# A change to a kernel

A Trainium2 kernel in Tile. Each change is traced through the code before it is run; then its result is given, and at the end why.

## The inputs

From the reference program:

~~~python
D_MODEL = 1024
BATCH = 1
SEQ = 256
DEPTH = 1
GRID_W = 64
CTX_LEN = 256
N_HEADS = 4
D_KEY = D_MODEL // 2
D_VAL = D_MODEL
HEAD_K = D_KEY // N_HEADS
HEAD_V = D_VAL // N_HEADS
DECAY_RANK = 16
DECAY_TAU = 16.0
CHUNK = 64
D_CONV = D_MODEL
CONV_W = 3
D_FF = ((-(-8 * D_MODEL // 3)) + 255) // 256 * 256
EPS = 1e-6
IN_SPLITS = (D_KEY, D_KEY, D_VAL, D_VAL, 2 * DECAY_RANK, D_CONV, D_CONV, D_CONV, D_MODEL, D_MODEL)
N_IN = sum(IN_SPLITS)
Q_BLOCK = 128
D_FF_2 = 2816
FFN_RES_WEIGHT = 0.5
ADA_SUBLAYERS = 3
ADA_WIDTH = ADA_SUBLAYERS * 3 * D_MODEL
MLA_HEADS = 8
MLA_Q_RANK = 256
MLA_KV_RANK = 128
MLA_NOPE = 64
MLA_ROPE = 32
MLA_V = 64
ROPE_THETA = 10000.0
CA_HEADS = 8
CA_HEAD_DIM = 64
CA_LEFT_CHUNKS = 8
CA_BAND = CA_LEFT_CHUNKS + 1
MAX_REL_DIST = 256
CA_WIDTH = CA_HEADS * CA_HEAD_DIM
MLA_OUT_WIDTH = MLA_HEADS * MLA_V
W_IN_COLS = MLA_Q_RANK + MLA_KV_RANK + MLA_ROPE + 3 * CA_WIDTH + 2 * D_MODEL
NEG_INF = -1e30
_drawn_inputs = setup_inputs
def setup_inputs(seed=0):
    out = dict(first_inputs(seed))
    for name, value in second_inputs(seed + 1).items():
        if name != "x":
            out[name + "_2"] = value
    return out
def setup_inputs(seed=0):
    import zlib
    import numpy as np
    out = dict(_drawn_inputs(seed))
    spreads = {}
    factors = {'ctx': 2.909,
     'c_ctx': 4.092,
     'b_ada': 4.261,
     'g_mix': 6.292,
     'w_dec_up': 3.168,
     'b_dec': 38.377,
     'g_head': 64.0,
     'g_ffn': 29.118,
     'g_final': 2.794,
     'mla_q_norm_2': 8.0,
     'mla_kv_norm_2': 3.252,
     'rel_bias_2': 4.617,
     'ffn2_norm_2': 3.999}
    for name, (base, spread) in spreads.items():
        noise = np.random.default_rng([zlib.crc32(name.encode()), seed]).standard_normal(out[name].shape)
        drawn = base * np.exp(spread * noise) if base else spread * noise
        out[name] = __import__('jax').numpy.asarray(drawn.astype(out[name].dtype))
    for name, factor in factors.items():
        out[name] = (out[name] * factor).astype(out[name].dtype)
    return out
~~~

## The kernel

This version passes the check below. Parts that the changes do not touch are left out, as marked.

~~~python
from contextlib import ExitStack
import numpy as np
import concourse.bass as bass
import concourse.tile as tile
from concourse import mybir
from concourse.masks import make_identity
from concourse._compat import with_exitstack
F32 = mybir.dt.float32
F32R = mybir.dt.float32r
BF16 = mybir.dt.bfloat16
I32 = mybir.dt.int32
U8 = mybir.dt.uint8
AF = mybir.ActivationFunctionType
ALU = mybir.AluOpType
ENG = mybir.EngineType
PSUM = bass.MemoryType.PSUM
P = 128
D = 1024
KT = 8
T = 256
NB = 2
F = 2816
FT = F // P
EPS = 1e-6
NPAGES = 14
RECENT = 16
SPARE = 8
HALVES = (slice(0, 512), slice(512, D))
LOOK = 2
AGE = 5
HF = 3
NEG = -1e30
QUEUE = ("f0", "f0", "f0", "f0", "f1", "f1", "gt1", "gt1", "gt2", "gt2", "f1", "f1", "g1", "g1",
         "m2", "m2", "m2", "m2", "g2", "g2", "f2", "f2", "f2", "f2", "g3", "g3")
POINTS = ("v0 v1 v2 v3 cv2 cv3 gb0 gb1 co1 g0 g1 f0i2 f0i4 f0i6 f0i8 f0i10 f0o1 f0o4 "
          "f1i2 f1i4 f1i6 f1i8 f1i10 f1o2 f2i3 f2i5").split()
C_Q, C_K, C_V, C_G, C_DD, C_CB, C_CC, C_CH, C_GA, C_GB = (
    0, 512, 1024, 2048, 3072, 3104, 4128, 5152, 6176, 7200)
C2_LAT, C2_CQ, C2_CK, C2_CV, C2_GA, C2_GB = 0, 416, 928, 1440, 1952, 2976
R_C, R_CC, R_C2, R_GMIX, R_BADA, R_GFFN, R_END = 0, 8, 16, 24, 32, 48, 56
R_ADA, R_WCONV, R_BDEC, R_QN, R_KVN, R_N1, R_MIXN, R_N2, R_END2 = 0, 64, 88, 96, 98, 99, 107, 115, 123
def flat(ap):
    return ap.rearrange("p a b -> p (a b)")
class Buf:
    def __init__(self, ap, page, off, size):
        self.ap, self.page, self.off, self.size = ap, page, off, size
class Page:
    def __init__(self, tile_, kind):
        self.tile, self.kind = tile_, kind
        self.free = [(8, 0, -1000)]
    def take(self, size, piece):
        z, off, stamp = piece
        self.free.remove(piece)
        while z > size:
            z //= 2
            self.free.append((z, off + z, stamp))
        return off
    def give(self, off, size, stamp):
        while size < 8:
            mate = next((f for f in self.free if f[0] == size and f[1] == off ^ size), None)
            if mate is None:
                break
            self.free.remove(mate)
            off &= ~size
            size *= 2
            stamp = max(stamp, mate[2])
        self.free.append((size, off, stamp))
class Arena:
    def __init__(self, pool, n):
        self.pool, self.n, self.open, self.clock, self.spare = pool, n, [], 0, 0
    def get(self, *dims, dt=F32):
        n = 1
        for d in dims:
            n *= d
        size = 1
        while size * 256 < n:
            size *= 2
        self.clock += 1
        found = [(self.clock - p[2] < RECENT, p[0], p[2], i) for i, pg in enumerate(self.open)
                 if pg.kind == dt for p in pg.free if p[0] >= size]
        best = min(found, default=None)
        if best is None or (best[0] and len(self.open) < self.n - self.spare):
            assert len(self.open) < self.n, "arena is full"
            pg = Page(self.pool.tile([P, 2048], dt, tag="page", name="page"), dt)
            self.open.append(pg)
            piece = pg.free[0]
        else:
            pg = self.open[best[3]]
            piece = next(p for p in pg.free if p[0] == best[1] and p[2] == best[2])
        off = pg.take(size, piece)
        ap = pg.tile[:, off * 256:off * 256 + n]
        if len(dims) == 2:
            ap = ap.rearrange("p (a b) -> p a b", a=dims[0])
        elif len(dims) == 3:
            ap = ap.rearrange("p (a b c) -> p a b c", a=dims[0], b=dims[1])
        return Buf(ap, pg, off, size)
    def put(self, *bufs):
        for b in bufs:
            b.page.give(b.off, b.size, self.clock)
            if b.page.free[0][0] == 8:
                self.open.remove(b.page)
def f_(ap):
    return ap.bitcast(F32)
@with_exitstack
def kernel_body(ctx: ExitStack, tc: tile.TileContext, I: dict, out: bass.AP):
    nc = tc.nc
    V, S, G, TE, SP = nc.vector, nc.scalar, nc.gpsimd, nc.tensor, nc.sync
    const = ctx.enter_context(tc.tile_pool(name="const", bufs=1))
    wrp = ctx.enter_context(tc.tile_pool(name="wrp", bufs=3))
    whp = ctx.enter_context(tc.tile_pool(name="whp", bufs=4))
    wlp = ctx.enter_context(tc.tile_pool(name="wlp", bufs=4))
    pgp = ctx.enter_context(tc.tile_pool(name="pgp", bufs=NPAGES))
    smp = ctx.enter_context(tc.tile_pool(name="smp", bufs=24))
    pa = ctx.enter_context(tc.tile_pool(name="pa", bufs=5, space=PSUM))
    pt = ctx.enter_context(tc.tile_pool(name="pt", bufs=3, space=PSUM))
    ar = Arena(pgp, NPAGES)
    def acc_bank():
        return pa.tile([P, 512], F32, tag="a", name="a")
    def tmp_bank():
        return pt.tile([P, 512], F32, tag="t", name="t")
    def small(n):
        return smp.tile([P, 16], F32, tag="s", name="s")[:, :n]
    ident = const.tile([P, P], F32, tag="ident", name="ident")
    make_identity(nc, ident)
    ones = const.tile([P, P], F32, tag="ones", name="ones")
    V.memset(ones, 1.0)
    mhalf = const.tile([P, 16], F32, tag="mhalf", name="mhalf")
    V.memset(mhalf, -0.5)
    sel = const.tile([P, 2], F32, tag="sel", name="sel")
    V.tensor_reduce(sel, ident.rearrange("p (g m) -> p m g", g=4)[:, 0:2, :],
                    axis=mybir.AxisListType.X, op=ALU.add)
    def rows(tile_, r0, src, eng=S):
        eng.dma_start(tile_[r0:r0 + src.shape[0], :], src)
    rows1b, rows2b = ar.get(P), ar.get(P)
    rows1, rows2 = rows1b.ap, rows2b.ap
    x_in = {}
    def load_tokens(m):
        for t in range(NB):
            x_in[m, t] = ar.get(D)
            SP.dma_start(x_in[m, t].ap, I[("x", "ctx")[m]][t * P:(t + 1) * P, :])
    raws = {}
    def load_raws(q):
        for which in (1, 0):
            c0 = (1 - which) * D + q * 256
            raws[which, q] = b = ar.get(KT, 256)
            SP.dma_start(b.ap, I["w_ada"][:, c0:c0 + 256].rearrange("(k p) c -> p k c", p=P))
    wdec = ar.get(2, 512)
    ev = ar.get(512)
    G.memset(wdec.ap, 0.0)
    load_tokens(0)
    rows(rows1, R_C, I["c"])
    rows(rows1, R_CC, I["c_ctx"])
    rows(rows1, R_C2, I["c_2"])
    rows(rows1, R_GMIX, I["g_mix"])
    rows(rows1, R_BADA, I["b_ada"][0:16, :])
    rows(rows1, R_GFFN, I["g_ffn"])
    load_raws(0)
    v1 = const.tile([P, R_END], F32, tag="v1", name="v1")
    v2 = const.tile([P, R_END2], F32, tag="v2", name="v2")
    ps = tmp_bank()
    TE.transpose(ps[:, :R_END], rows1[:R_END, :], ident[:R_END, :R_END])
    V.tensor_copy(v1, ps[:, :R_END])
    def vcol2(r, n=1):
        return v2[:, r:r + n]
    cs1 = const.tile([P, KT, 32], F32, tag="cs1", name="cs1")
    V.memset(cs1, 0.0)
    S.activation(cs1[:, :, 0:1], v1[:, R_C:R_C + 8].unsqueeze(2), AF.Silu)
    S.activation(cs1[:, :, 1:2], v1[:, R_CC:R_CC + 8].unsqueeze(2), AF.Silu)
    cs2 = const.tile([P, KT], F32, tag="cs2", name="cs2")
    S.activation(cs2, v1[:, R_C2:R_C2 + 8], AF.Silu)
    def vcol(r, n=1):
        return v1[:, r:r + n]
    def rstd_of(ss, n, inv):
        ms = small(n)
        V.tensor_scalar(ms, ss, inv, EPS, op0=ALU.mult, op1=ALU.add)
        r = small(n)
        G.tensor_tensor(r, ms, mhalf[:, :n], op=ALU.pow)
        return r
    def normed(src):
        xn = ar.get(D)
        ss = small(1)
        S.activation(xn.ap, src, AF.Square, accum_out=ss)
        r = rstd_of(ss, 1, 1.0 / D)
        V.tensor_scalar(xn.ap[:, :512], src[:, :512], r, None, op0=ALU.mult)
        S.activation(xn.ap[:, 512:], src[:, 512:], AF.Copy, scale=r)
        return xn
    class Act:
        def __init__(self, nk):
            self.h, self.l = ar.get(nk, T, dt=F32R), ar.get(nk, T, dt=F32R)
            self.H, self.L = self.h.ap, self.l.ap
        def drop(self):
            ar.put(self.h, self.l)
        def hs(self, k, sl):
            return self.H[:, k, sl]
        def ls(self, k, sl):
            return self.L[:, k, sl]
    TS = [slice(0, P), slice(P, 2 * P)]
    ALLT = slice(0, T)
    def norm_mod_T(src, t, AB, act):
        xn = normed(src)
        for g in range(2):
# ... lines 202 to 229 left out
        ar.put(xn)
    def split_T(src, t, act):
        nk = src.shape[1] // P
        for g in range(0, nk, 4):
            n = min(4, nk - g)
            ps = tmp_bank().rearrange("p (a b) -> p a b", a=4)
            for j in range(n):
                TE.transpose(ps[:, j, :], src[:, (g + j) * P:(g + j + 1) * P], ident)
            kk = slice(g, g + n)
            S.copy(act.H[:, kk, TS[t]], ps[:, :n, :])
            V.tensor_sub(act.L[:, kk, TS[t]], ps[:, :n, :], f_(act.H[:, kk, TS[t]]))
    plan, made, taken = [], [], [0]
    class Slab:
        def __init__(self, w, r0, nk, c0, n):
            raw = wrp.tile([P, 2048], F32, tag="raw", name="raw")[:, :nk * n]
            SP.dma_start(raw.rearrange("p (k c) -> p k c", k=nk),
                         I[w][r0:r0 + nk * P, c0:c0 + n].rearrange("(k p) c -> p k c", p=P))
            self.raw, self.k0, self.nk = raw, r0 // P, nk
        def split(self):
            raw, nk = self.raw, self.nk
            n = raw.shape[1]
            hi = whp.tile([P, 2048], F32R, tag="hi", name="hi")[:, :n]
            S.copy(hi, raw)
            lo = wlp.tile([P, 2048], F32R, tag="lo", name="lo")[:, :n]
            V.tensor_sub(lo, raw, f_(hi))
            self.H = hi.rearrange("p (k c) -> p k c", k=nk)
            self.L = lo.rearrange("p (k c) -> p k c", k=nk)
    def ahead(n):
        while len(made) < min(len(plan), n):
            made.append(Slab(*plan[len(made)]))
            made[-1].split()
    def take(*spec):
        i = taken[0]
        assert plan[i] == spec, (plan[i], spec)
        ahead(i + 1 + LOOK)
        taken[0] += 1
        s, made[i] = made[i], None
        return s
    def plan_tok(w, c0, n):
        plan.extend((w, r, 4, c0, n) for r in (0, 512))
    def plan_out(w, nk):
        plan.extend((w, i * 2 * P, 2, 0, D) for i in range(nk // 2))
    def plan_ffn(w1, w2):
        for r in (0, 512):
            plan.extend((w1, r, 4, c, 512) for c in (0, F))
        for p in range(2, FT // 2):
            plan.extend((w1, 0, KT, c + p * 256, 256) for c in (0, F))
        plan_out(w2, FT)
# ... lines 278 to 305 left out
    def mm_tok(ps, act, k, t, slab, kk, cs, start, stop):
        xh, xl = act.hs(k, TS[t]), act.ls(k, TS[t])
        wh, wl = slab.H[:, kk, cs], slab.L[:, kk, cs]
        TE.matmul(ps, lhsT=xh, rhs=wh, start=start, stop=False)
        TE.matmul(ps, lhsT=xh, rhs=wl, start=False, stop=False)
        TE.matmul(ps, lhsT=xl, rhs=wh, start=False, stop=stop)
    def mm_col(ps, act, k, slab, kk, cs, start, stop):
        xh, xl = act.hs(k, ALLT), act.ls(k, ALLT)
        wh, wl = slab.H[:, kk, cs], slab.L[:, kk, cs]
        TE.matmul(ps, lhsT=wh, rhs=xh, start=start, stop=False)
        TE.matmul(ps, lhsT=wh, rhs=xl, start=False, stop=False)
        TE.matmul(ps, lhsT=wl, rhs=xh, start=False, stop=stop)
    def proj_cols(act, w, c0, m):
        slab = take(w, 0, KT, c0, m * P)
        ps = acc_bank().rearrange("p (a b) -> p a b", a=2)
        for i in range(m):
            for k in range(KT):
                mm_col(ps[:, i, :], act, k, slab, k, slice(i * P, (i + 1) * P),
                       start=(i == 0 and k == 0), stop=(i == m - 1 and k == KT - 1))
        return ps
    def proj_tok_slab(pss, act, w, r0, c0, n):
        s = take(w, r0, 4, c0, n)
        for kk in range(4):
            for t in range(NB):
                k = s.k0 + kk
                mm_tok(pss[t][:, :n], act, k, t, s, kk, slice(0, n), k == 0, k == KT - 1)
    def proj_tok(act, w, c0, n):
        pss = [acc_bank() for _ in range(NB)]
        for r in (0, 512):
            proj_tok_slab(pss, act, w, r, c0, n)
        return pss
# ... lines 337 to 340 left out
        def go(s, t, halves=HALVES):
            for kk in range(2):
                k = s.k0 + kk
                act, ka = act_of(k)
                for cs in halves:
                    mm_tok(pss[t][cs.start // 512], act, ka, t, s, kk, cs, k == 0, k == nk - 1)
# ... lines 347 to 368 left out
    def ada_acc(w, c0, cs):
        acc = ar.get(512)
        for half in range(2):
            rb = ar.get(4, 512)
            raw = rb.ap
            r0 = half * 512
            SP.dma_start(raw, w[r0:r0 + 512, c0:c0 + 512].rearrange("(k p) c -> p k c", p=P))
            for kk in range(4):
                k = half * 4 + kk
                if k == 0:
                    V.tensor_scalar(acc.ap, raw[:, kk, :], cs[:, k:k + 1], None, op0=ALU.mult)
                else:
                    V.scalar_tensor_tensor(acc.ap, raw[:, kk, :], cs[:, k:k + 1], acc.ap,
                                           op0=ALU.mult, op1=ALU.add)
            ar.put(rb)
        return acc
    cs1v = const.tile([P, KT], F32, tag="cs1v", name="cs1v")
    S.activation(cs1v, v1[:, R_C:R_C + 8], AF.Silu)
    def ada_gate(w, b, c0, cs, half, gate_of, scale):
        acc = ada_acc(w, c0 + half * 512, cs)
        brow = ar.get(512)
        r = (c0 + half * 512) // P
        SP.dma_start(brow.ap[0:1, :], b[r:r + 4, :].rearrange("(o r) c -> o (r c)", o=1))
        V.tensor_add(acc.ap[0:1, :], acc.ap[0:1, :], brow.ap[0:1, :])
        ar.put(brow)
        dst = gate_of()
        def rest():
            ps = tmp_bank()
            TE.matmul(ps, lhsT=ones, rhs=acc.ap, start=True, stop=True)
            S.activation(dst.ap[:, half * 512:half * 512 + 512], ps, AF.Copy, scale=scale)
            ar.put(acc)
        return rest
    def ada_vec(w, c0, cs, half, AB, which, bcol, gcol):
        acc = ada_acc(w, c0 + half * 512, cs)
        def rest():
            ps = tmp_bank()
            for j in range(4):
                TE.matmul(ps[:, j:j + 1], lhsT=acc.ap[:, j * P:(j + 1) * P], rhs=ones[:, 0:1],
                          start=True, stop=True)
            hs = slice(half * 4, half * 4 + 4)
            if which == 1:
                V.tensor_add(AB[:, 1, hs], ps[:, 0:4], bcol[:, hs])
            else:
                tmp = small(4)
                V.tensor_add(tmp, ps[:, 0:4], bcol[:, hs])
                V.scalar_tensor_tensor(AB[:, 0, hs], tmp, 1.0, gcol[:, hs],
                                       op0=ALU.add, op1=ALU.mult)
            ar.put(acc)
        return rest
    def ab_tile(i):
        return const.tile([P, 2, KT], F32, tag=f"ab{i}", name=f"ab{i}")
    jobs = []
    jobs = {}
    def vec_jobs(name, w, c_sh, c_sc, cs, AB, b_sh, b_sc, gcol):
        jobs[name] = []
        for half in range(2):
            jobs[name].append(lambda half=half: ada_vec(w, c_sh, cs, half, AB, 1, b_sh, None))
            jobs[name].append(lambda half=half: ada_vec(w, c_sc, cs, half, AB, 0, b_sc, gcol))
    gate = {}
    def gate_jobs(name, w, b, c0, cs, scale):
        def gate_of():
            if name not in gate:
                gate[name] = ar.get(D)
            return gate[name]
        jobs[name] = [lambda half=half: ada_gate(w, b, c0, cs, half, gate_of, scale)
                      for half in range(2)]
    pending, clock = [], [0]
    def flush(age=0):
        while pending and clock[0] - pending[0][0] >= age:
            pending.pop(0)[1]()
    queue = list(QUEUE)
    def made_all(*names):
        assert not pending and not any(jobs[n] for n in names)
    def at(point, age=2):
        clock[0] += age
        flush(AGE)
        for _ in range(POINTS.count(point)):
            if queue:
                pending.append((clock[0], jobs[queue.pop(0)].pop(0)()))
    AB_f0, AB_f1, AB_m2, AB_f2 = (ab_tile(i) for i in range(4))
    wa, wa2, b1, b2 = I["w_ada"], I["w_ada_2"], I["b_ada"], I["b_ada_2"]
# ... lines 450 to 461 left out
    AB1 = [const.tile([P, 2, KT], F32, tag=f"abs{m}", name=f"abs{m}") for m in range(2)]
    xT = [ar.get(KT, T), ar.get(KT, T)]
    def start_norm(m):
        for t in range(NB):
            x, junk = x_in[m, t].ap, flat(xT[m].ap)[:, t * D:(t + 1) * D]
            ss = small(1)
            S.activation(junk, x, AF.Square, accum_out=ss)
            r = rstd_of(ss, 1, 1.0 / D)
            V.tensor_scalar(x, x, r, None, op0=ALU.mult)
    def start_transpose(m):
        for t in range(NB):
            for g in range(2):
                ps = tmp_bank().rearrange("p (a b) -> p a b", a=4)
                for j in range(4):
                    k = 4 * g + j
                    TE.transpose(ps[:, j, :], x_in[m, t].ap[:, k * P:(k + 1) * P], ident)
                (V.tensor_copy if g else S.copy)(xT[m].ap[:, 4 * g:4 * g + 4, TS[t]], ps)
            ar.put(x_in[m, t])
    def start_gemv(q):
        ps = acc_bank()
        for i, which in enumerate((1, 0)):
            rb = raws[which, q]
            for s in range(2):
                for g in range(4):
                    TE.matmul(ps[32 * g:32 * g + 32, i * 256:i * 256 + 256],
                              lhsT=cs1[:, 4 * s + g, :], rhs=rb.ap[:, 4 * s + g, :],
                              start=(s == 0), stop=(s == 1), tile_position=(0, 32 * g))
            ar.put(rb)
        S.copy(ev.ap, ps)
    def start_ab(q):
        hs = slice(q * 2, q * 2 + 2)
        pv = tmp_bank()[:, 0:8].rearrange("p (a b) -> p a b", a=4)
        for j in range(4):
            TE.matmul(pv[:, j, :], lhsT=ev.ap[:, j * P:(j + 1) * P], rhs=sel,
                      start=True, stop=True)
        for m in range(2):
            V.tensor_add(AB1[m][:, 1, hs], pv[:, 0:2, m], vcol(R_BADA + 2 * q, 2))
            tmp = small(2)
            V.tensor_add(tmp, pv[:, 2:4, m], vcol(R_BADA + 8 + 2 * q, 2))
            V.scalar_tensor_tensor(AB1[m][:, 0, hs], tmp, 1.0, vcol(R_GMIX + 2 * q, 2),
                                   op0=ALU.add, op1=ALU.mult)
    def start_modulate(q, ms=(0, 1)):
        for m in ms:
            for k in (2 * q, 2 * q + 1):
                S.activation(hT[m].H[:, k, :], xT[m].ap[:, k, :], AF.Identity,
                             bias=AB1[m][:, 1, k:k + 1], scale=AB1[m][:, 0, k:k + 1])
                V.tensor_scalar(xT[m].ap[:, k, :], xT[m].ap[:, k, :], AB1[m][:, 0, k:k + 1],
                                AB1[m][:, 1, k:k + 1], op0=ALU.mult, op1=ALU.add)
                V.tensor_sub(hT[m].L[:, k, :], xT[m].ap[:, k, :], f_(hT[m].H[:, k, :]))
    def late_loads():
        rows(rows2, R_ADA, I["b_ada"][24:40, :], SP)
        for i in range(3):
            rows(rows2, R_ADA + 16 + 16 * i, I["b_ada_2"][24 * i:24 * i + 16, :], SP)
        rows(rows2, R_WCONV, I["w_conv"], SP)
        rows(rows2, R_BDEC, I["b_dec"], SP)
        rows(rows2, R_QN, I["mla_q_norm_2"], SP)
        rows(rows2, R_KVN, I["mla_kv_norm_2"], SP)
        rows(rows2, R_N1, I["ffn1_norm_2"], SP)
        rows(rows2, R_MIXN, I["mix_norm_2"], SP)
        rows(rows2, R_N2, I["ffn2_norm_2"], SP)
        SP.dma_start(wdd.ap, I["w_in"][:, C_DD:C_DD + 32].rearrange("(k p) c -> p k c", p=P))
        for g in range(4):
            for d in range(2):
                r0 = 32 * g + 16 * d
                SP.dma_start(wdec.ap[r0:r0 + 16, d, :], I["w_dec_up"][d])
    with tc.manual_schedule(engines={ENG.PE, ENG.Activation, ENG.DVE}):
        slabs = []
        def load_k(q):
            if q:
                load_raws(q)
            slabs.append(Slab("w_in", q * 256, 2, C_K, 512))
        load_k(0)
        load_tokens(1)
# ... lines 535 to 537 left out
        def k_tile(k, ms=(0, 1)):
            w = slabs[k // 2]
            for m in ms:
                for i, (wp, xp) in enumerate(((w.H, hT[m].H), (w.H, hT[m].L), (w.L, hT[m].H))):
                    for h in range(4):
                        TE.matmul(psk[h][:, m, :], lhsT=wp[:, k % 2, h * P:(h + 1) * P],
                                  rhs=xp[:, k, :], start=(k == 0 and m == 0 and i == 0),
                                  stop=(k == KT - 1 and m == 1 and i == 2))
# ... lines 546 to 550 left out
        hT = [Act(KT), Act(KT)]
# ... lines 552 to 577 left out
        ahead(2)
        wdd = ar.get(KT, 32)
        late_loads()
        k_tile(5, (1,))
# ... lines 582 to 584 left out
    for h in range(4):
        S.copy(kT[1].ap[:, h, :], psk[h][:, 1, :])
        V.tensor_copy(kT[0].ap[:, h, :], psk[h][:, 0, :])
    psd = acc_bank().rearrange("p (a b) -> p a b", a=2)
    for s in range(2):
        for mi, m in enumerate((1, 0)):
            for part in range(2):
                for g in range(4):
                    k = 4 * s + g
                    src = (hT[m].hs if part == 0 else hT[m].ls)(k, ALLT)
                    TE.matmul(psd[32 * g:32 * g + 32, mi, :], lhsT=wdd.ap[:, k, :], rhs=f_(src),
                              start=(s == 0 and mi == 0 and part == 0),
                              stop=(s == 1 and mi == 1 and part == 1),
                              tile_position=(0, 32 * g))
    ps = tmp_bank()
    TE.transpose(ps[:, :R_END2], rows2[:R_END2, :], ident[:R_END2, :R_END2])
    V.tensor_copy(v2, ps[:, :R_END2])
    ar.put(rows1b, rows2b, ev)
    ddT = ar.get(2, T)
    V.tensor_copy(ddT.ap, psd)
    ar.put(wdd)
    ar.put(*xT)
    ar.spare = SPARE
    msk = const.tile([P, 2, NB, P], U8, tag="msk", name="msk")
    mf = ar.get(2, P)
    G.memset(mf.ap, 1.0)
    G.affine_select(out=mf.ap[:, 0, :], in_=mf.ap[:, 0, :], compare_op=ALU.is_ge, fill=0.0,
                    base=0, pattern=[[1, P]], channel_multiplier=-1)
    G.affine_select(out=mf.ap[:, 1, :], in_=mf.ap[:, 1, :], compare_op=ALU.is_ge, fill=0.0,
                    base=0, pattern=[[-1, P]], channel_multiplier=1)
    G.memset(mf.ap[0:64, :, 64:128], 0.0)
    G.memset(mf.ap[64:128, :, 0:64], 0.0)
    for d in range(2):
        G.tensor_copy(msk[:, d], mf.ap[:, d:d + 1, :].to_broadcast([P, NB, P]))
    ar.put(mf)
    rst = []
    for d in range(2):
        b = ar.get(4, 64)
        G.memset(b.ap, 1.0)
        G.memset(b.ap[:, :, 63 * d:63 * d + 1], 0.0)
        rst.append(b)
    zero = const.tile([P, 512], BF16, tag="zero", name="zero")
    G.memset(zero, 0.0)
    onesr = ar.get(T)
    G.memset(onesr.ap, 1.0)
    vt = [ar.get(NB, D), ar.get(NB, D)]
    oss = const.tile([P, 8], F32, tag="oss", name="oss")
    ITAU = 1.0 / 16.0
    laT, kdc, S0, head = {}, {}, {}, {}
    def hcols(h):
        return slice(h * T, (h + 1) * T)
    def gla_decay(hs):
        tms = {}
        with tc.manual_schedule(engines={mybir.EngineType.Activation}):
            gla_decay_(hs, tms)
    def gla_decay_(hs, tms):
        for h in hs:
            for d in range(2):
                psz = tmp_bank()
                TE.matmul(psz, lhsT=wdec.ap[:, d, h * P:(h + 1) * P], rhs=flat(ddT.ap),
                          start=True, stop=True)
                bd = vcol2(R_BDEC + d * 4 + h)
                tm, mn = ar.get(512), ar.get(512)
                S.activation(tm.ap, psz, AF.Abs, bias=bd)
                V.tensor_scalar(mn.ap, psz, bd, 0.0, op0=ALU.add, op1=ALU.min)
                S.activation(tm.ap, tm.ap, AF.Exp, scale=-1.0)
                tms[d, h] = tm, mn
        for tm, _ in tms.values():
            S.activation(tm.ap, tm.ap, AF.Ln, bias=1.0)
        for (d, h), (tm, mn) in tms.items():
            laT[d, h], E = ar.get(T), ar.get(T)
            V.tensor_sub(laT[d, h].ap, mn.ap[:, T:], tm.ap[:, T:])
            V.tensor_sub(tm.ap[:, :T], mn.ap[:, :T], tm.ap[:, :T])
            lc = tm.ap
            if d == 0:
                V.memset(E.ap[:, T - 1:T], 0.0)
                V.tensor_tensor_scan(E.ap[:, T - 2::-1], onesr.ap[:, 1:], lc[:, T - 1:0:-1],
                                     0.0, op0=ALU.mult, op1=ALU.add)
            else:
                V.memset(E.ap[:, 0:1], 0.0)
                V.tensor_tensor_scan(E.ap[:, 1:], onesr.ap[:, 1:], lc[:, :T - 1],
                                     0.0, op0=ALU.mult, op1=ALU.add)
            S.activation(E.ap, E.ap, AF.Exp, scale=ITAU)
            V.tensor_mul(E.ap, E.ap, kT[1].ap[:, h, :])
            kdc[d, h] = E
            ar.put(tm, mn)
    def gla_context(h):
        ps = tmp_bank().rearrange("p (a b) -> p a b", a=4)
        for d in range(2):
            for t in range(NB):
                TE.transpose(ps[:, 2 * d + t, :], kdc[d, h].ap[:, TS[t]], ident)
        kc = ar.get(4, P)
        S.copy(kc.ap, ps)
        ps = tmp_bank().rearrange("p (a b) -> p a b", a=2)
        for d in range(2):
            ar.put(kdc[d, h])
# ... lines 681 to 712 left out
    def gla_scores(h):
# ... lines 714 to 721 left out
        TE.matmul(psf, lhsT=zero[:, :P], rhs=zero, start=True, stop=False)
        pss = psf.rearrange("p (d a b) -> p d a b", d=2, a=2)
        for d in range(2):
            e1, e2 = flat(g[d][0].ap), flat(g[d][1].ap)
            for t in range(NB):
                for c in range(4):
                    j0, c0 = 32 * c, 64 * (c // 2)
                    i0, i1 = (c0, c0 + 64) if c % 2 == d else (j0, j0 + 32)
                    TE.matmul(pss[j0:j0 + 32, d, t, i0:i1],
                              lhsT=e2[:, t * P + j0:t * P + j0 + 32],
                              rhs=e1[:, t * P + i0:t * P + i1],
                              start=False, stop=(d == 1 and t == 1), tile_position=(0, j0))
        g["sm"] = sm = ar.get(2, NB, P)
        G.memset(sm.ap, 0.0)
        V.copy_predicated(sm.ap, msk, pss)
        V.tensor_add(sm.ap[:, 0], sm.ap[:, 0], sm.ap[:, 1])
        for d in range(2):
            ar.put(*g[d][:3])
    def gla_states(h):
        g = head[h]
        g["St"] = {}
        for d in range(2):
            order = (0, 1, 2, 3) if d == 0 else (3, 2, 1, 0)
            st = {order[0]: S0[d, h]}
            bank = None
            for i in range(3):
                n = order[i]
                o = 64 * (n % 2)
                if i % 2 == 0:
                    bank = tmp_bank().rearrange("p (a b) -> p a b", a=2)
                TE.matmul(bank[:, i % 2, :], lhsT=g["kds"].ap[o:o + 64, 2 * d + n // 2, :],
                          rhs=vt[0].ap[o:o + 64, n // 2, hcols(h)], start=True, stop=True)
                st[order[i + 1]] = ar.get(T)
                V.scalar_tensor_tensor(st[order[i + 1]].ap, st[n].ap, g[d][4][:, n:n + 1],
                                       bank[:, i % 2, :], op0=ALU.mult, op1=ALU.add)
            g["St"][d] = st
        ar.put(g["kds"])
    def gla_outputs(h):
        g = head[h]
        for t in range(NB):
            po = tmp_bank()[:, 0:T]
            TE.matmul(po, lhsT=g["sm"].ap[:, 0, t, :], rhs=vt[0].ap[:, t, hcols(h)],
                      start=True, stop=False)
            for d in range(2):
                for i in range(2):
                    n = 2 * t + i
                    TE.matmul(po[64 * i:64 * i + 64, :], lhsT=g[d][3].ap[:, n, :],
                              rhs=g["St"][d][n].ap, start=False, stop=(d == 1))
            S.copy(o_all.ap[:, t, hcols(h)], po)
            junk = ar.get(T)
            S.activation(junk.ap, po, AF.Square, accum_out=oss[:, t * 4 + h:t * 4 + h + 1])
            ar.put(junk)
        ar.put(g["sm"], g[0][3], g[1][3], *g["St"][0].values(), *g["St"][1].values())
    for c in range(2):
        pss = [acc_bank() for _ in range(4)]
        for r in (0, 512):
            s = take("w_in", r, 4, C_V + c * 512, 512)
            at(f"v{2 * c + r // 512}")
            for kk in range(4):
                k = s.k0 + kk
                for i in range(4):
                    m, t = (1, i) if i < 2 else (0, i - 2)
                    mm_tok(pss[i], hT[m], k, t, s, kk, slice(0, 512), k == 0, k == KT - 1)
                if kk == 1 and c == 1:
                    gla_context(r // 512)
            if r == 0:
                gla_decay((2 * c, 2 * c + 1))
        for i in range(4):
            m, t = (1, i) if i < 2 else (0, i - 2)
            (S.copy if i % 2 else V.tensor_copy)(vt[m].ap[:, t, c * 512:c * 512 + 512], pss[i])
    ar.put(wdec, ddT, onesr)
    hT[1].drop()
    hx = hT[0]
    qT = ar.get(4, T)
    for j in range(2):
        ps = proj_cols(hx, "w_in", C_Q + j * 256, 2)
        gla_context(2 + j)
        S.activation(qT.ap[:, 2 * j:2 * j + 2, :], ps, AF.Copy, scale=float(P) ** -0.5)
    ar.put(kT[1], vt[1])
    o_all = ar.get(NB, D)
    side = []
    stages = (gla_factors, gla_scores, gla_states, gla_outputs)
    for i in range(2 * 4 + 3):
        for j, st in reversed(list(enumerate(stages))):
            if (i - j) % 2 == 0 and 0 <= (i - j) // 2 < 4:
                side.append(lambda st=st, h=(i - j) // 2: st(h))
    def step():
        if side:
            side.pop(0)()
# ... lines 811 to 850 left out
    def conv_done(t, pss):
        for c in range(2):
            cs = slice(c * 512, c * 512 + 512)
            V.tensor_mul(yc.ap[:, t, cs], yc.ap[:, t, cs], pss[c])
# ... lines 855 to 887 left out
    def gla_done(t, pss):
        for c in range(2):
            cs = slice(c * 512, c * 512 + 512)
            V.tensor_mul(sga.ap[:, t, cs], sga.ap[:, t, cs], pss[c])
            V.tensor_add(sga.ap[:, t, cs], sga.ap[:, t, cs], yc.ap[:, t, cs])
        split_T(sga.ap[:, t, :], t, mg)
# ... lines 894 to 897 left out
    def residual(t, pss, gate):
        tmp = ar.get(D)
        for c in range(2):
            cs = slice(c * 512, c * 512 + 512)
            V.tensor_mul(tmp.ap[:, cs], pss[c], gate.ap[:, cs])
            V.tensor_add(xr[t][:, cs], xr[t][:, cs], tmp.ap[:, cs])
        ar.put(tmp)
# ... lines 905 to 909 left out
    def mix_done(t, pss):
        made_all("f0", "gt1")
        residual(t, pss, gate["gt1"])
        if t == 0:
            state["h"] = Act(KT)
        norm_mod_T(xr[t], t, AB_f0, state["h"])
# ... lines 916 to 918 left out
    def ffn(h, w1, w2, done, name):
        m = [[ar.get(2, T, dt=F32R), ar.get(2, T, dt=F32R)] for _ in range(FT // 2)]
        class M:
            def __init__(self, hb, lb):
                self.H, self.L = hb.ap, lb.ap
            def hs(self, k, sl):
                return self.H[:, k, sl]
            def ls(self, k, sl):
                return self.L[:, k, sl]
        ms = [M(a, b) for a, b in m]
# ... lines 929 to 966 left out
    def ffn0_done(t, pss):
        made_all("f1", "gt2")
        residual(t, pss, gate["gt2"])
        junk = ar.get(D)
        ss = small(1)
        S.activation(junk.ap, xr[t], AF.Square, accum_out=ss)
        ar.put(junk)
        r = rstd_of(ss, 1, 1.0 / D)
        V.scalar_tensor_tensor(xr[t], xr[t], r, gfb.ap, op0=ALU.mult, op1=ALU.mult)
        if t == 0:
            state["h"] = Act(KT)
        norm_mod_T(xr[t], t, AB_f1, state["h"])
    ffn(state["h"], "w_ffn_in", "w_ffn_out", ffn0_done, "f0")
    ar.put(gate["gt2"], gfb)
    def ffn1_done(t, pss):
        made_all("m2", "g1")
        residual(t, pss, gate["g1"])
        if t == 0:
            state["h"] = Act(KT)
        norm_mod_T(xr[t], t, AB_m2, state["h"])
# ... lines 987 to 989 left out
    posi = const.tile([P, NB], I32, tag="posi", name="posi")
    SP.dma_start(posi, I["positions_2"].rearrange("o (b p) -> p (o b)", p=P))
    invf = const.tile([P, 16], F32, tag="invf", name="invf")
# ... lines 993 to 995 left out
    rot = const.tile([P, 3, NB, 16], F32, tag="rot", name="rot")
# ... lines 997 to 999 left out
    MAGIC = 12582912.0
# ... lines 1001 to 1008 left out
    S.activation(cos_, ang, AF.Sin, scale=0.5)
# ... lines 1010 to 1014 left out
    kpe = const.tile([P, NB, 32], F32, tag="kpe", name="kpe")
    sl_l, sl_v = [None, None], [None, None]
    def rope(dst, src, t, nh, shape):
        c = cos_[:, t:t + 1, :].to_broadcast([P, nh, 16])
        s = sin_[:, t:t + 1, :].to_broadcast([P, nh, 16])
        tm = ar.get(4, nh, 16)
        x1, x2 = src[:, :, 0:16], src[:, :, 16:32]
        V.tensor_mul(tm.ap[:, 0], x1, c)
        V.tensor_mul(tm.ap[:, 1], x2, s)
        V.tensor_mul(tm.ap[:, 2], x1, s)
        V.tensor_mul(tm.ap[:, 3], x2, c)
        V.tensor_sub(dst[:, :, 0:16], tm.ap[:, 0], tm.ap[:, 1])
        V.tensor_add(dst[:, :, 16:32], tm.ap[:, 2], tm.ap[:, 3])
        ar.put(tm)
    for t in range(NB):
        psl, psv = acc_bank(), acc_bank()
        for half in range(2):
# ... lines 1032 to 1050 left out
        ps = tmp_bank().rearrange("p (a b) -> p a b", a=4)
# ... lines 1052 to 1085 left out
        for src, dst in ((qc, qmT), (kc, kmT)):
# ... lines 1087 to 1097 left out
    def rel_bias_tile(h):
        b = ar.get(T)
        SP.dma_start(b.ap, bass.AP(I["rel_bias_2"].tensor, h * 513 + 129, [[1, P], [1, T]]))
        G.memset(b.ap[0:64, 0:64], NEG)
        return b
# ... lines 1103 to 1105 left out
    banks = {}
# ... lines 1107 to 1115 left out
        ps = tmp_bank()
# ... lines 1117 to 1136 left out
    def att_transpose(a):
        ps = tmp_bank()
        for i in range(3):
            TE.transpose(ps[:, i * P:(i + 1) * P], a["s"].ap[:, i * P:(i + 1) * P], ident)
        ar.put(a["s"])
        a["pT"] = ar.get(384)
        S.copy(a["pT"].ap, ps[:, :384])
# ... lines 1144 to 1146 left out
        j, r0 = h // 2, 64 * (h % 2)
# ... lines 1148 to 1196 left out
    def branch(w, act, done):
        slabs = [take(w, 0, 4, c * 512, 512) for c in range(2)]
        for t in range(NB):
            for c in range(2):
                ps = acc_bank()
                for k in range(4):
                    mm_tok(ps, act, k, t, slabs[c], k, slice(0, 512), k == 0, k == 3)
                done(t, c, ps)
    def b_done(t, c, ps):
        v = sig[1].ap[:, t, c * 512:c * 512 + 512]
        V.tensor_mul(v, v, ps)
    def a_done(t, c, ps):
        cs = slice(c * 512, c * 512 + 512)
        v = sig[0].ap[:, t, cs]
        V.tensor_mul(v, v, ps)
        V.tensor_add(v, v, sig[1].ap[:, t, cs])
        if c == 1:
            split_T(sig[0].ap[:, t, :], t, mg2)
# ... lines 1215 to 1219 left out
    def mix2_done(t, pss):
        made_all("f2", "g2")
        residual(t, pss, gate["g2"])
        if t == 0:
            state["h"] = Act(KT)
        norm_mod_T(xr[t], t, AB_f2, state["h"])
# ... lines 1226 to 1248 left out
        for eng, cs in zip((SP, S), HALVES):
            eng.dma_start(out[t * P:(t + 1) * P, cs], y.ap[:, cs])
    ffn(state["h"], "ffn2_w_in_2", "ffn2_w_out_2", ffn2_done, "f2")
_LAYOUT = {
# ... lines 1253 to 1258 left out
    "ffn1_norm_2": (8, 128), "ffn1_w_in_2": (1024, 5632), "ffn1_w_out_2": (2816, 1024),
    "mix_norm_2": (8, 128), "w_in_2": (1024, 4000), "mla_q_norm_2": (2, 128),
    "mla_w_uq_2": (256, 768), "mla_kv_norm_2": (1, 128), "mla_w_ukv_2": (128, 1024),
    "rel_bias_2": (8, 513), "w_branch_a_2": (512, 1024), "w_branch_b_2": (512, 1024),
    "w_out_2": (1024, 1024), "ffn2_norm_2": (8, 128), "ffn2_w_in_2": (1024, 5632),
    "ffn2_w_out_2": (2816, 1024), "final_norm_2": (1, 1024),
}
def _arrays(inputs):
    res = {}
    for name, shape in _LAYOUT.items():
        a = np.asarray(inputs[name])
        if name == "rel_bias_2":
            a = a[0].T
        res[name] = np.ascontiguousarray(a.reshape(shape))
    res["inv_freq"] = (np.float32(10000.0) ** (-np.arange(0, 32, 2, dtype=np.float32)
                                               / np.float32(32))).reshape(1, 16)
    return res
def kernel(**inputs):
    import concourse.bacc as _bacc
    from concourse.bass_utils import run_bass_kernel_spmd as _run
    nc = _bacc.Bacc("TRN2", target_bir_lowering=False, num_devices=1)
    arrays = {f"in_{k}_dram": a for k, a in _arrays(inputs).items()}
    aps = {}
    for k, a in arrays.items():
        aps[k[3:-5]] = nc.dram_tensor(k, a.shape, mybir.dt.from_np(a.dtype),
                                      kind="ExternalInput").ap()
    out = nc.dram_tensor("out_0_dram", (256, 1024), F32, kind="ExternalOutput").ap()
    with tile.TileContext(nc) as tc:
        kernel_body(tc, aps, out)
    r = _run(nc, [arrays], core_ids=[0])
    return r.results[0]["out_0_dram"].reshape(1, 256, 1024)
~~~

## The check

Each version is built for the chip and then run in the instruction-level simulator with its race detector on. The run must end, and the outputs must be finite and agree with the reference within bounds. A version can fail by a data race, a semaphore race, a deadlock, NaN or inf, wrong values, a read of memory that it has not written, or a refusal by the build. The simulator fills memory that was never written with NaN and refuses most reads of bytes that still belong to an earlier tile. Tile gives a tile its slot at its first write; tiles of one tag take their slots in the order in which the code first writes them, while other ready work may be reordered; a deadlock over slots is found when the kernel is built.

## Change 1, to the kernel above

~~~diff
--- before.py
+++ after.py
@@ -29,11 +29,12 @@
 LOOK = 2
 AGE = 5
 HF = 3
+STATES = ((0, 0, 0, 0), (1, 3, 1, 0), (1, 2, 0, 1), (0, 1, 1, 1), (0, 2, 2, 0), (1, 1, 3, 0))
 NEG = -1e30
 QUEUE = ("f0", "f0", "f0", "f0", "f1", "f1", "gt1", "gt1", "gt2", "gt2", "f1", "f1", "g1", "g1",
          "m2", "m2", "m2", "m2", "g2", "g2", "f2", "f2", "f2", "f2", "g3", "g3")
-POINTS = ("v0 v1 v2 v3 cv2 cv3 gb0 gb1 co1 g0 g1 f0i2 f0i4 f0i6 f0i8 f0i10 f0o1 f0o4 "
-          "f1i2 f1i4 f1i6 f1i8 f1i10 f1o2 f2i3 f2i5").split()
+POINTS = ("v0 v1 v2 v3 cv2 cv3 gb0 gb1 co1 g0 g1 f0i2 f0i4 f0i6 f0i8 f0i10 f0o1 f0o4 f1i2 "
+          "f1i4 f1i6 f1i8 f1i10 f1o2 f2i3 f2i5").split()
 C_Q, C_K, C_V, C_G, C_DD, C_CB, C_CC, C_CH, C_GA, C_GB = (
     0, 512, 1024, 2048, 3072, 3104, 4128, 5152, 6176, 7200)
 C2_LAT, C2_CQ, C2_CK, C2_CV, C2_GA, C2_GB = 0, 416, 928, 1440, 1952, 2976
@@ -122,17 +123,21 @@
         return smp.tile([P, 16], F32, tag="s", name="s")[:, :n]
     ident = const.tile([P, P], F32, tag="ident", name="ident")
     make_identity(nc, ident)
-    ones = const.tile([P, P], F32, tag="ones", name="ones")
-    V.memset(ones, 1.0)
+    onesr = const.tile([P, P], F32R, tag="onesr", name="onesr")
+    V.memset(f_(onesr), 1.0)
     mhalf = const.tile([P, 16], F32, tag="mhalf", name="mhalf")
     V.memset(mhalf, -0.5)
+    fold = const.tile([P, P], F32, tag="fold", name="fold")
+    for g in range(4):
+        rs = slice(32 * g, 32 * g + 32)
+        G.tensor_copy(fold[rs, :].rearrange("p (a b) -> p a b", a=4),
+                      ident[rs, rs].unsqueeze(1).to_broadcast([32, 4, 32]))
     sel = const.tile([P, 2], F32, tag="sel", name="sel")
     V.tensor_reduce(sel, ident.rearrange("p (g m) -> p m g", g=4)[:, 0:2, :],
                     axis=mybir.AxisListType.X, op=ALU.add)
-    def rows(tile_, r0, src, eng=S):
-        eng.dma_start(tile_[r0:r0 + src.shape[0], :], src)
     rows1b, rows2b = ar.get(P), ar.get(P)
     rows1, rows2 = rows1b.ap, rows2b.ap
+    S.dma_start(rows1[:R_END, :], I["rows1"])
     x_in = {}
     def load_tokens(m):
         for t in range(NB):
@@ -148,12 +153,6 @@
     ev = ar.get(512)
     G.memset(wdec.ap, 0.0)
     load_tokens(0)
-    rows(rows1, R_C, I["c"])
-    rows(rows1, R_CC, I["c_ctx"])
-    rows(rows1, R_C2, I["c_2"])
-    rows(rows1, R_GMIX, I["g_mix"])
-    rows(rows1, R_BADA, I["b_ada"][0:16, :])
-    rows(rows1, R_GFFN, I["g_ffn"])
     load_raws(0)
     v1 = const.tile([P, R_END], F32, tag="v1", name="v1")
     v2 = const.tile([P, R_END2], F32, tag="v2", name="v2")
@@ -382,6 +381,12 @@
                                            op0=ALU.mult, op1=ALU.add)
             ar.put(rb)
         return acc
+    def in_two(acc):
+        hi, lo = ar.get(512, dt=F32R), ar.get(512, dt=F32R)
+        S.copy(hi.ap, acc.ap)
+        V.tensor_sub(lo.ap, acc.ap, f_(hi.ap))
+        ar.put(acc)
+        return hi, lo
     cs1v = const.tile([P, KT], F32, tag="cs1v", name="cs1v")
     S.activation(cs1v, v1[:, R_C:R_C + 8], AF.Silu)
     def ada_gate(w, b, c0, cs, half, gate_of, scale):
@@ -391,33 +396,34 @@
         SP.dma_start(brow.ap[0:1, :], b[r:r + 4, :].rearrange("(o r) c -> o (r c)", o=1))
         V.tensor_add(acc.ap[0:1, :], acc.ap[0:1, :], brow.ap[0:1, :])
         ar.put(brow)
+        parts = in_two(acc)
         dst = gate_of()
         def rest():
             ps = tmp_bank()
-            TE.matmul(ps, lhsT=ones, rhs=acc.ap, start=True, stop=True)
+            for i, part in enumerate(parts):
+                TE.matmul(ps, lhsT=onesr, rhs=part.ap, start=(i == 0), stop=(i == 1))
             S.activation(dst.ap[:, half * 512:half * 512 + 512], ps, AF.Copy, scale=scale)
-            ar.put(acc)
+            ar.put(*parts)
         return rest
     def ada_vec(w, c0, cs, half, AB, which, bcol, gcol):
         acc = ada_acc(w, c0 + half * 512, cs)
         def rest():
-            ps = tmp_bank()
+            ps = tmp_bank().rearrange("p (a b) -> p a b", a=4)
             for j in range(4):
-                TE.matmul(ps[:, j:j + 1], lhsT=acc.ap[:, j * P:(j + 1) * P], rhs=ones[:, 0:1],
-                          start=True, stop=True)
+                TE.transpose(ps[:, j, :], acc.ap[:, j * P:(j + 1) * P], ident)
             hs = slice(half * 4, half * 4 + 4)
+            tmp = small(4)
+            V.tensor_reduce(tmp, ps, axis=mybir.AxisListType.X, op=ALU.add)
             if which == 1:
-                V.tensor_add(AB[:, 1, hs], ps[:, 0:4], bcol[:, hs])
+                V.tensor_add(AB[:, 1, hs], tmp, bcol[:, hs])
             else:
-                tmp = small(4)
-                V.tensor_add(tmp, ps[:, 0:4], bcol[:, hs])
+                V.tensor_add(tmp, tmp, bcol[:, hs])
                 V.scalar_tensor_tensor(AB[:, 0, hs], tmp, 1.0, gcol[:, hs],
                                        op0=ALU.add, op1=ALU.mult)
             ar.put(acc)
         return rest
     def ab_tile(i):
         return const.tile([P, 2, KT], F32, tag=f"ab{i}", name=f"ab{i}")
-    jobs = []
     jobs = {}
     def vec_jobs(name, w, c_sh, c_sc, cs, AB, b_sh, b_sc, gcol):
         jobs[name] = []
@@ -509,16 +515,7 @@
                                 AB1[m][:, 1, k:k + 1], op0=ALU.mult, op1=ALU.add)
                 V.tensor_sub(hT[m].L[:, k, :], xT[m].ap[:, k, :], f_(hT[m].H[:, k, :]))
     def late_loads():
-        rows(rows2, R_ADA, I["b_ada"][24:40, :], SP)
-        for i in range(3):
-            rows(rows2, R_ADA + 16 + 16 * i, I["b_ada_2"][24 * i:24 * i + 16, :], SP)
-        rows(rows2, R_WCONV, I["w_conv"], SP)
-        rows(rows2, R_BDEC, I["b_dec"], SP)
-        rows(rows2, R_QN, I["mla_q_norm_2"], SP)
-        rows(rows2, R_KVN, I["mla_kv_norm_2"], SP)
-        rows(rows2, R_N1, I["ffn1_norm_2"], SP)
-        rows(rows2, R_MIXN, I["mix_norm_2"], SP)
-        rows(rows2, R_N2, I["ffn2_norm_2"], SP)
+        SP.dma_start(rows2[:R_END2, :], I["rows2"])
         SP.dma_start(wdd.ap, I["w_in"][:, C_DD:C_DD + 32].rearrange("(k p) c -> p k c", p=P))
         for g in range(4):
             for d in range(2):
@@ -588,21 +585,25 @@
     psd = acc_bank().rearrange("p (a b) -> p a b", a=2)
     for s in range(2):
         for mi, m in enumerate((1, 0)):
-            for part in range(2):
-                for g in range(4):
-                    k = 4 * s + g
-                    src = (hT[m].hs if part == 0 else hT[m].ls)(k, ALLT)
-                    TE.matmul(psd[32 * g:32 * g + 32, mi, :], lhsT=wdd.ap[:, k, :], rhs=f_(src),
-                              start=(s == 0 and mi == 0 and part == 0),
-                              stop=(s == 1 and mi == 1 and part == 1),
-                              tile_position=(0, 32 * g))
+            for g in range(4):
+                k = 4 * s + g
+                TE.matmul(psd[32 * g:32 * g + 32, mi, :], lhsT=wdd.ap[:, k, :],
+                          rhs=xT[m].ap[:, k, :], start=(s == 0 and mi == 0),
+                          stop=(s == 1 and mi == 1), tile_position=(0, 32 * g))
     ps = tmp_bank()
     TE.transpose(ps[:, :R_END2], rows2[:R_END2, :], ident[:R_END2, :R_END2])
     V.tensor_copy(v2, ps[:, :R_END2])
     ar.put(rows1b, rows2b, ev)
-    ddT = ar.get(2, T)
-    V.tensor_copy(ddT.ap, psd)
-    ar.put(wdd)
+    dsum, ddT, wds = ar.get(512), ar.get(512, dt=F32R), ar.get(2, 512, dt=F32R)
+    V.tensor_copy(dsum.ap, flat(psd))
+    ps = tmp_bank()
+    TE.matmul(ps, lhsT=fold, rhs=dsum.ap, start=True, stop=True)
+    S.copy(ddT.ap, ps)
+    S.copy(wds.ap, wdec.ap)
+    for rs in (slice(32, 64), slice(96, P)):
+        V.tensor_sub(ddT.ap[rs], ps[rs], f_(ddT.ap[rs]))
+    V.tensor_sub(wds.ap[64:], wdec.ap[64:], f_(wds.ap[64:]))
+    ar.put(wdd, dsum, wdec)
     ar.put(*xT)
     ar.spare = SPARE
     msk = const.tile([P, 2, NB, P], U8, tag="msk", name="msk")
@@ -625,8 +626,8 @@
         rst.append(b)
     zero = const.tile([P, 512], BF16, tag="zero", name="zero")
     G.memset(zero, 0.0)
-    onesr = ar.get(T)
-    G.memset(onesr.ap, 1.0)
+    ones_t = ar.get(T)
+    G.memset(ones_t.ap, 1.0)
     vt = [ar.get(NB, D), ar.get(NB, D)]
     oss = const.tile([P, 8], F32, tag="oss", name="oss")
     ITAU = 1.0 / 16.0
@@ -641,7 +642,7 @@
         for h in hs:
             for d in range(2):
                 psz = tmp_bank()
-                TE.matmul(psz, lhsT=wdec.ap[:, d, h * P:(h + 1) * P], rhs=flat(ddT.ap),
+                TE.matmul(psz, lhsT=wds.ap[:, d, h * P:(h + 1) * P], rhs=ddT.ap,
                           start=True, stop=True)
                 bd = vcol2(R_BDEC + d * 4 + h)
                 tm, mn = ar.get(512), ar.get(512)
@@ -658,11 +659,11 @@
             lc = tm.ap
             if d == 0:
                 V.memset(E.ap[:, T - 1:T], 0.0)
-                V.tensor_tensor_scan(E.ap[:, T - 2::-1], onesr.ap[:, 1:], lc[:, T - 1:0:-1],
+                V.tensor_tensor_scan(E.ap[:, T - 2::-1], ones_t.ap[:, 1:], lc[:, T - 1:0:-1],
                                      0.0, op0=ALU.mult, op1=ALU.add)
             else:
                 V.memset(E.ap[:, 0:1], 0.0)
-                V.tensor_tensor_scan(E.ap[:, 1:], onesr.ap[:, 1:], lc[:, :T - 1],
+                V.tensor_tensor_scan(E.ap[:, 1:], ones_t.ap[:, 1:], lc[:, :T - 1],
                                      0.0, op0=ALU.mult, op1=ALU.add)
             S.activation(E.ap, E.ap, AF.Exp, scale=ITAU)
             V.tensor_mul(E.ap, E.ap, kT[1].ap[:, h, :])
@@ -739,22 +740,22 @@
             ar.put(*g[d][:3])
     def gla_states(h):
         g = head[h]
-        g["St"] = {}
-        for d in range(2):
-            order = (0, 1, 2, 3) if d == 0 else (3, 2, 1, 0)
-            st = {order[0]: S0[d, h]}
-            bank = None
-            for i in range(3):
-                n = order[i]
-                o = 64 * (n % 2)
-                if i % 2 == 0:
-                    bank = tmp_bank().rearrange("p (a b) -> p a b", a=2)
-                TE.matmul(bank[:, i % 2, :], lhsT=g["kds"].ap[o:o + 64, 2 * d + n // 2, :],
-                          rhs=vt[0].ap[o:o + 64, n // 2, hcols(h)], start=True, stop=True)
-                st[order[i + 1]] = ar.get(T)
-                V.scalar_tensor_tensor(st[order[i + 1]].ap, st[n].ap, g[d][4][:, n:n + 1],
-                                       bank[:, i % 2, :], op0=ALU.mult, op1=ALU.add)
-            g["St"][d] = st
+        order = ((0, 1, 2, 3), (3, 2, 1, 0))
+        banks = [tmp_bank().rearrange("p (a b) -> p a b", a=2) for _ in range(3)]
+        banks.append(acc_bank().rearrange("p (a b) -> p a b", a=2))
+        grow = {}
+        for i, (d, n, bank, half) in enumerate(STATES):
+            o = 64 * (n % 2)
+            grow[d, n] = banks[bank][:, half, :]
+            TE.matmul(grow[d, n], lhsT=g["kds"].ap[o:o + 64, 2 * d + n // 2, :],
+                      rhs=vt[0].ap[o:o + 64, n // 2, hcols(h)], start=True, stop=True)
+        g["St"] = {d: {order[d][0]: S0[d, h]} for d in range(2)}
+        for i in range(3):
+            for d in range(2):
+                st, n = g["St"][d], order[d][i]
+                b = st[order[d][i + 1]] = ar.get(T)
+                V.scalar_tensor_tensor(b.ap, st[n].ap, g[d][4][:, n:n + 1], grow[d, n],
+                                       op0=ALU.mult, op1=ALU.add)
         ar.put(g["kds"])
     def gla_outputs(h):
         g = head[h]
@@ -789,7 +790,7 @@
         for i in range(4):
             m, t = (1, i) if i < 2 else (0, i - 2)
             (S.copy if i % 2 else V.tensor_copy)(vt[m].ap[:, t, c * 512:c * 512 + 512], pss[i])
-    ar.put(wdec, ddT, onesr)
+    ar.put(wds, ddT, ones_t)
     hT[1].drop()
     hx = hT[0]
     qT = ar.get(4, T)
@@ -1270,6 +1271,12 @@
         if name == "rel_bias_2":
             a = a[0].T
         res[name] = np.ascontiguousarray(a.reshape(shape))
+    b, b2 = res["b_ada"], res["b_ada_2"]
+    res["rows1"] = np.concatenate([res["c"], res["c_ctx"], res["c_2"], res["g_mix"], b[0:16],
+                                   res["g_ffn"]])
+    res["rows2"] = np.concatenate([b[24:40], b2[0:16], b2[24:40], b2[48:64], res["w_conv"],
+                                   res["b_dec"], res["mla_q_norm_2"], res["mla_kv_norm_2"],
+                                   res["ffn1_norm_2"], res["mix_norm_2"], res["ffn2_norm_2"]])
     res["inv_freq"] = (np.float32(10000.0) ** (-np.arange(0, 32, 2, dtype=np.float32)
                                                / np.float32(32))).reshape(1, 16)
     return res
~~~

### Trace

1. The hunks, in order.
- `STATES` is added; `POINTS` is re-wrapped.
- `ones` (F32) becomes `onesr` (F32R), set by `V.memset(f_(onesr), 1.0)`; new `fold` [128,128], four GpSimd copies.
- `rows` and six loads go; one DMA fills `rows1[:56]`.
- `in_two` splits `acc` into F32R `hi`, `lo`; `ada_gate` runs two matmuls into one `pt` bank.
- `ada_vec` uses four transposes and a `tensor_reduce` from PSUM.
- `late_loads` fills `rows2[:123]` with one DMA.
- `psd` matmuls read `xT[m]`; new `dsum`, `wds` and a `fold` matmul; `ddT` becomes F32R.
- Arena `onesr` is renamed `ones_t`; `gla_decay_` reads `wds`, `ddT`.
- `gla_states` takes three `pt` banks and one `pa` bank.
- The host builds `rows1`, `rows2`.

2. Host rows. `POINTS` splits into the same 26 words. `rows1`: 8+8+8+8+16+8 = 56 = `R_END`, at offsets 0, 8, 16, 24, 32, 48. `rows2`: `b2[24*i:24*i+16]` for i = 0, 1, 2 gives 0:16, 24:40, 48:64, as concatenated; 64 rows, then `R_WCONV` 64, `R_BDEC` 88, 96, 98, 99, 107, 115, end 123. The `_LAYOUT` shapes of `w_conv` and `b_dec` are left out; the constants imply 24 and 8 rows. The transposes read only `[:R_END]` and `[:R_END2]`, both written. The seven plus ten small DMAs took only their own completion waits with them.

3. `fold`. For g = 0, `fold[0:32]` receives `ident[0:32,0:32]` four times; for g = 3, `fold[96:128]` receives `ident[96:128,96:128]`. So `fold[p,c]` is 1 where p mod 32 equals c mod 32. Input and output share partitions, the four writes are disjoint, and both operands are SBUF, which GpSimd reaches. The read of `ident` is a tracked read after `make_identity`.

4. `onesr`. Who writes it? Only `V.memset(f_(onesr), 1.0)`, an instruction whose output dtype is float32. Who reads it? `TE.matmul(ps, lhsT=onesr, rhs=part.ap, ...)`, as float32r. Every other printed F32R matmul operand is written under its own dtype: `S.copy(hi, raw)`, `V.tensor_sub(lo, raw, f_(hi))`, `act.H`, `act.L`; `f_` appears there on reads only. Is an F32R operand produced by a float32 write accepted? The Trainium skill, "DMA: Bandwidth & Descriptors", states that a float32r destination always casts, so float32r is a distinct written format and not a label on float32 bytes. Whether the build checks the producer of a float32r operand, the Trainium skill does not say. The value 1.0 is exact in any narrower format, so numbers cannot go wrong here; only a refusal can. The suspicion stays open. The old arena name `onesr` is fully renamed, so no assignment shadows the constant.

5. `in_two` and `ada_gate`. `acc` is fully written by `ada_acc` (k = 0 writes all 512 columns). `hi` comes from `S.copy`, `lo` from a subtraction whose two SBUF inputs start at partition 0. `ar.put(acc)` follows both reads in trace order; a later writer of that piece waits on them as a write after read on the page tile. In `rest`, i = 0 has `start=True`, i = 1 adds: ones·hi + ones·lo is the old column sum. Each pending gate job now holds two size-2 pieces of an F32R page instead of one F32 piece, and may open a page out of 14. The arena total cannot be formed from the printed lines; "arena is full" is a residual risk.

6. `ada_vec`. Transpose j writes `ps[:, j, :]`, 128 fp32 columns; four fill 512 columns, one bank. `ps[c, j, p] = acc[p, 128j + c]`; the reduce over X sums p and yields [128,4], the old `ps[:, 0:4]`. One PSUM input, all columns written. `V.tensor_add(tmp, tmp, bcol)` is an exact in-place update. Closed by the shapes.

7. `psd` from `xT`. `start_modulate` leaves `xT[m][:, k]` as scale·x + bias and defines L = xT − H, so xT equals H + L up to rounding. Both operands are F32. `ar.put(*xT)` stands after these matmuls. The calls of `start_modulate` are in left-out lines; its printed body writes `xT` and `hT` for the same (m, k). Flags, quadrant g: (s0, mi0) starts, clearing that bank and quadrant, and writes columns 0:256; (s0, mi1) finds clear bits at 256:512 and overwrites; s = 1 adds to both. Quadrant g holds k = g plus k = 4+g.

8. The fold and the split. `ps[c, n]` sums `dsum[p, n]` over the four quadrants, so each quadrant holds the full dd. `S.copy(ddT.ap, ps)` writes hi everywhere; partitions 32:64 and 96:128 then become `ps − hi`. `wds` is hi on 0:64 and lo on 64:128. `wdec` holds the same 32 rows in every quadrant, with zeros from `G.memset`. Products: quadrant 0 wh·dh, 1 wh·dl, 2 wl·dh, 3 wl·dl; the sum is w·d. The subtractions on `ddT` have one PSUM input and one SBUF input with the same start; the one on `wds` has two SBUF inputs at partition 64, the same quadrant. Ranges 32:64, 96:128 and 64:128 start on quadrant boundaries. ScalarE's read of `ps` precedes VectorE's through the dependency on `ddT`. `wdec` is put after its last read; `wds`, `ddT` are put after both `gla_decay` calls. The decay matmul has 128 F32R weights and 512 columns, one bank.

9. `gla_states` banks. With o = 64·(n mod 2): entry (0,0) o=0, bank 0 half 0; (1,3) o=64, bank 1 half 0; (1,2) o=0, bank 0 half 1; (0,1) o=64, bank 1 half 1; (0,2) o=0, bank 2; (1,1) o=64, bank 3. The Trainium skill, "PSUM — Partial Sum Buffer", warns that different row tiles must not write one bank together; each bank here sees one row tile. It also states that a starting matmul clears bits and not data, so half 0 survives the start on half 1. The chains need (0,0), (0,1), (0,2), (1,3), (1,2), (1,1): all six keys exist.

10. Slots. `pt` has 3 slots and all three tiles are written before their readers run. They wait for earlier `t` tiles to release; a stage called while an outer `t` tile still has readers that need the stage's own work could deadlock. In the printed code each `tmp_bank` is consumed within its function. The `pa` tile needs a fifth slot beside at most four printed open accumulators; the callers of `step()` are left out, so a count of five open banks cannot be excluded. Readers run in the order (0,0), (1,3), (0,1), (1,2), (0,2), (1,1), each after its matmul, with no cycle among them. Unused halves of banks 2 and 3 are never read.

11. Weighing. Values, flags, row tiles and first reads close on printed lines. Three build-time risks remain: the float32 write of `onesr` consumed as float32r (step 4), arena pages (step 5), the extra `pa` slot (step 10). The last two depend on left-out lines and have no printed evidence. The first is printed and breaks the kernel's otherwise uniform practice, yet no stated rule refuses it, and the bytes are fully written by `V.memset(f_(onesr), 1.0)` before the first gate matmul. That read is the riskiest new access, and that line closes it for data. The forecast is a pass, with a refusal by the build as the likeliest alternative.

Verdict before the run: it passes the check (chance of passing: 60 in 100).

### Result

The version passed the check.

## Why change 1 passed

A near version failed with a data race:

~~~text
PsumBankConflict: PSUM bank conflict (core 0): PE WRITE(t_1429) and the earlier PE WRITE(t_1429) both use PSUM bank 5, partitions 0-31, and nothing orders them: the earlier instruction is PE instruction #775 and engine PE is only synchronized with PE instructions through #725. PSUM collision: two Tensor Engine matmuls from different row tiles (stationary operands at SBUF partitions 64 and 0, tiling mode 64x128) write the same PSUM bank quadrant (partitions 0-127 and 0-127) without ordering. The PE array runs different row tiles of one tiling mode concurrently; on trn2 this is NRT error 1004 (PSUM_COLLISION) at 4 or more fp32 columns per matmul and silently wrong sums at 1-2 columns.
[cut]
~~~

From that version to this one:

~~~diff
--- before.py
+++ after.py
@@ -30,5 +30,5 @@
 AGE = 5
 HF = 3
-STATES = ((0, 0, 0, 0), (1, 3, 1, 0), (1, 2, 0, 1), (0, 1, 2, 0), (0, 2, 1, 1), (1, 1, 2, 1))
+STATES = ((0, 0, 0, 0), (1, 3, 1, 0), (1, 2, 0, 1), (0, 1, 1, 1), (0, 2, 2, 0), (1, 1, 3, 0))
 NEG = -1e30
 QUEUE = ("f0", "f0", "f0", "f0", "f1", "f1", "gt1", "gt1", "gt2", "gt2", "f1", "f1", "g1", "g1",
@@ -743,4 +743,5 @@
         order = ((0, 1, 2, 3), (3, 2, 1, 0))
         banks = [tmp_bank().rearrange("p (a b) -> p a b", a=2) for _ in range(3)]
+        banks.append(acc_bank().rearrange("p (a b) -> p a b", a=2))
         grow = {}
         for i, (d, n, bank, half) in enumerate(STATES):
~~~

The fragile place is `gla_states`, where the code now writes six matmuls back to back, ahead of every reader. With `o = 64 * (n % 2)`, three use the row tile at partition 0 and three the one at 64. A bank holds two 256-column halves, so each row tile needs two banks, four in all. `STATES` gives banks 0 and 2 to o = 0 and banks 1 and 3 to o = 64. `banks.append(acc_bank()...)` supplies the fourth.

The deciding rule is in the Trainium skill, "PSUM — Partial Sum Buffer", and the message agrees with it: matmuls from different row tiles of one tiling mode must not write one bank and quadrant unordered. The near version had three banks. Its `(1, 3, 1, 0)` (o = 64) and `(0, 2, 1, 1)` (o = 0) share `banks[1]`, the only mixed bank, and are likely the pair reported at "partitions 64 and 0". At 256 columns the message puts this at error 1004.

The old kernel also paired o = 0 and o = 64 in one `bank`. There a `V.scalar_tensor_tensor` reading that bank stood between the two matmuls and likely ordered them through a cross-engine wait. This change moved that read after all six matmuls. A chip run of this version: not run.

The trace in hindsight. Step 9 decided it: "each bank here sees one row tile" holds for all six entries. Step 11 ranked the `onesr` read as riskiest, while the near version broke on the bank assignment. No step noted that the VectorE read between the row tiles had moved.

Step 2 is false in "seven plus ten small DMAs": six were removed for `rows1` and eleven (1 + 3 + 7) for `rows2`.

The pass settles, for build and simulator, the float32 memset of `onesr` (step 4), arena pages (step 5) and the extra `pa` slot (step 10). Steps 2, 5, 7 and 10 rested partly on left-out lines: `_LAYOUT` shapes, arena total, `start_modulate` calls, callers of `step()`.

To carry over. When matmuls are regrouped back to back and the reads that stood between them move later, list each matmul's operand start partition and its PSUM bank. Check that no bank quadrant receives unordered writes from two row tiles of one tiling mode.
